# A change to a kernel

A Trainium2 kernel in Tile. Each change is traced through the code before it is run; then its result is given, and at the end why.

## The inputs

From the reference program:

~~~python
D_MODEL = 1024
BATCH = 1
SEQ = 1024
DEPTH = 1
N_MIXERS = 2
EPS = 1e-6
PLE_DIM = 256
SSD_EXPAND = 2
SSD_D_INNER = SSD_EXPAND * D_MODEL
SSD_HEAD_DIM = 64
SSD_N_HEADS = SSD_D_INNER // SSD_HEAD_DIM
SSD_N_GROUPS = 4
SSD_D_STATE = 128
SSD_CONV = 4
SSD_CHUNK = 128
SSD_CONV_DIM = SSD_D_INNER + 2 * SSD_N_GROUPS * SSD_D_STATE
SSD_IN_DIM = SSD_D_INNER + SSD_CONV_DIM + SSD_N_HEADS
SB_HEAD_DIM = 128
SB_N_HEADS = D_MODEL // SB_HEAD_DIM
SB_Q_BLOCK = 128
MOE_GROUPS = 8
MOE_EXPERTS_PER_GROUP = 8
MOE_EXPERTS = MOE_GROUPS * MOE_EXPERTS_PER_GROUP
MOE_TOP_K = 2
MOE_D_FF = 512
MOE_ROW_BLOCK = 128
N_SSD_LAYERS = (DEPTH + N_MIXERS - 1) // N_MIXERS
N_SB_LAYERS = DEPTH // N_MIXERS
kernel_name = "hybrid_ssd_stickbreaking_hmoe"
~~~

The reference program's inputs, by name, type and shape:

~~~text
x: float32 [1, 1024, 1024]
p: float32 [1, 1, 1024, 256]
ssd_norm: float32 [1, 1024]
ssd_w_in: float32 [1, 1024, 5152]
ssd_conv_w: float32 [1, 4, 3072]
ssd_conv_b: float32 [1, 3072]
ssd_dt_bias: float32 [1, 32]
ssd_a_log: float32 [1, 32]
ssd_d: float32 [1, 32]
ssd_gnorm: float32 [1, 2048]
ssd_w_out: float32 [1, 2048, 1024]
sb_norm: float32 [0, 1024]
sb_w_qkv: float32 [0, 1024, 3072]
sb_w_o: float32 [0, 1024, 1024]
moe_norm: float32 [1, 1024]
moe_w_rg: float32 [1, 1024, 8]
moe_b_rg: float32 [1, 8]
moe_w_re: float32 [1, 1024, 64]
moe_b_re: float32 [1, 64]
moe_w_gate: float32 [1, 64, 1024, 512]
moe_w_up: float32 [1, 64, 1024, 512]
moe_w_down: float32 [1, 64, 512, 1024]
ple_norm: float32 [1, 1024]
ple_w_gate: float32 [1, 1024, 1024]
ple_b_gate: float32 [1, 1024]
ple_w_proj: float32 [1, 256, 1024]
final_norm: float32 [1024]
~~~

## The kernel

This version passes the check below. Parts that the changes do not touch are left out, as marked.

~~~python
import math
from contextlib import ExitStack
import concourse.bass as bass
import concourse.tile as tile
from concourse import mybir
F32 = mybir.dt.float32
F32R = mybir.dt.float32r
BF = mybir.dt.bfloat16
I32 = mybir.dt.int32
U32 = mybir.dt.uint32
AF = mybir.ActivationFunctionType
OP = mybir.AluOpType
PSUM = bass.MemoryType.PSUM
DRAM = bass.MemoryType.DRAM
T, D = 1024, 1024
DI, NH, HD, NG, NS, Q = 2048, 32, 64, 4, 128, 128
NCH = T // Q
KD = D // 128
HT, HC = T // 2, NCH // 2
EPS = 1e-6
NE, NGR, EPG, FF = 64, 8, 8, 512
CAP, GCAP = 64, 256
PD = 256
NOROW = 1.0e6
RING = 7
def bcast_rows(ap, n, off, width, extra=None):
    return bass.AP(tensor=ap.tensor, offset=ap.offset + off, ap=[[0, n]] + (extra or []) + [[1, width]])
def r_(ap):
    return ap.bitcast(F32)
class K:
# ... lines 31 to 33 left out
    def pool(self, name, bufs=1, space=None, stack=None, **kw):
        if space is not None:
            kw["space"] = space
        return (stack or self.ctx).enter_context(self.tc.tile_pool(name=name, bufs=bufs, **kw))
    def rsqrt(self, out, ssq, n, tmp):
        nc = self.nc
        a, s, r = tmp
        nc.vector.tensor_scalar(a, ssq, 1.0 / n, EPS, op0=OP.mult, op1=OP.add)
        nc.scalar.activation(s, a, AF.Sqrt)
        nc.vector.reciprocal(r, s)
        nc.vector.tensor_mul(s, r, r)
        nc.vector.tensor_mul(s, s, a)
        nc.vector.tensor_scalar(s, s, -0.5, 1.5, op0=OP.mult, op1=OP.add)
        nc.vector.tensor_mul(out, r, s)
    def split(self, dst_h, dst_l, src):
        self.nc.scalar.activation(dst_h, src, AF.Copy)
        self.nc.vector.tensor_sub(dst_l, src, r_(dst_h))
    def consts(self):
# ... lines 52 to 56 left out
        self.ident = c.tile([128, 128], F32, name="ident")
        nc.vector.tensor_scalar(self.ident, jp, 0.0, None, op0=OP.is_equal)
# ... lines 59 to 61 left out
        self.ones = c.tile([128, 1], F32, name="ones")
        nc.vector.memset(self.ones, 1.0)
# ... lines 64 to 66 left out
        self.tris = c.tile([128, 128], BF, name="tris")
        nc.vector.tensor_scalar(self.tris, jp, 0.0, None, op0=OP.is_gt)
# ... lines 69 to 81 stand in the diff
        dsk = vec.tile([128, 16], F32, name="dsk")
        db = vec.tile([128, NH], F32, name="db")
        al = vec.tile([128, NH], F32, name="al")
        wd = vec.tile([128, KD, NH], F32, name="wd")
        wdh = vec.tile([128, KD, NH], F32R, name="wdh")
        wdl = vec.tile([128, KD, NH], F32R, name="wdl")
# ... lines 88 to 96 stand in the diff
        xTp = self.pool("xT", 1, **kw)
        w_in = a["w_in"].rearrange("(k p) c -> p k c", p=128)
        nc.sync.dma_start(g_bc, bcast_rows(a["ssd_norm"], 128, 0, D))
        def small_loads():
            nc.sync.dma_start(wd, w_in[:, :, 2 * DI + 1024:2 * DI + 1024 + NH])
            for t_, n in ((convw, "convw"), (convb, "convb"), (gn, "gnorm"), (dsk, "dskip")):
                nc.scalar.dma_start(t_, a[n])
            nc.scalar.dma_start(db, bcast_rows(a["dt_bias"], 128, 0, NH))
            nc.scalar.dma_start(al, bcast_rows(a["a_log"], 128, 0, NH))
            nc.scalar.activation(al, al, AF.Exp)
            self.split(wdh, wdl, wd)
# ... lines 108 to 116 stand in the diff
                nc.scalar.activation(xs, xt, AF.Square, accum_out=ss)
# ... lines 118 to 140 stand in the diff
            sh = [128, HC, NH]
# ... lines 142 to 147 stand in the diff
            nc.scalar.activation(e, e, AF.Exp)
            nc.vector.tensor_scalar(s, e, 2.0, None, op0=OP.add)
            nc.vector.reciprocal(s, s)
            nc.vector.tensor_mul(s, s, e)
            nc.vector.tensor_mul(q, s, s)
            nc.vector.tensor_scalar(e, q, 2.0 / 17, 2.0 / 15, op0=OP.mult, op1=OP.add)
            for n in (13, 11, 9, 7, 5, 3, 1):
                nc.vector.tensor_mul(e, e, q)
                nc.vector.tensor_scalar(e, e, 2.0 / n, None, op0=OP.add)
# ... lines 157 to 172 stand in the diff
            for i, c in enumerate(c0):
                nc.sync.dma_start(w[:, :, i * n:(i + 1) * n], w_in[:, :, c:c + n])
            return w
        def proj(w, i, x):
            wh = wsp.tile([128, KD, 128], F32R, name="wh")
            wl = wsp.tile([128, KD, 128], F32R, name="wl")
            self.split(wh, wl, w[:, :, i * 128:(i + 1) * 128])
            ps = self.ps_mm.tile([128, 512], F32, name="mm")
            mm3(ps, wh, wl, x)
            return ps
        def conv_tile(hf, w, i, x, m):
            raw = rawp.tile([128, 3 + HT], F32, name="raw")
            if hf == 0:
                nc.gpsimd.memset(raw[:, 0:3], 0.0)
            else:
                nc.gpsimd.tensor_copy(raw[:, 0:3], carry[:, m])
            ps = proj(w, i, x)
            nc.scalar.activation(raw[:, 3:], ps, AF.Copy)
            if hf == 0:
                nc.gpsimd.tensor_copy(carry[:, m], raw[:, HT:HT + 3])
            o = xbcp.tile([128, HT], F32, name="xbc")
            nc.scalar.activation(o, raw[:, 3:], AF.Identity, scale=convw[:, m, 3:4], bias=convb[:, m:m + 1])
            for j in range(3):
                nc.vector.scalar_tensor_tensor(o, raw[:, j:j + HT], convw[:, m, j:j + 1], o,
                                               op0=OP.mult, op1=OP.add)
            nc.scalar.activation(o, o, AF.Silu)
            return o
        def z_tile(w, i, x):
# ... lines 201 to 227 stand in the diff
                pxf = px.rearrange("p h d -> p (h d)")
                for j in range(4):
                    nc.tensor.transpose(pxf[:, j * 128:(j + 1) * 128], xT[j][:, cs], self.ident)
# ... lines 231 to 258 stand in the diff
                    nc.tensor.matmul(o, lhsT=xc[:, h], rhs=ac[:, h], start=True, stop=(cg == 0))
                    if cg:
                        nc.tensor.matmul(o, lhsT=state[:, h], rhs=ec[:, h], start=False, stop=True)
                if not last:
                    pst = self.ps_y.tile([128, 8, HD], F32, name="pst")
                    nc.tensor.matmul(pst, lhsT=bt, rhs=xd, start=True, stop=True)
                    if cg:
# ... lines 266 to 273 stand in the diff
                for j in range(4):
                    nc.vector.tensor_mul(yz[:, j], yz[:, j], zT[j][:, cs])
                yzs.append(yz)
# ... lines 277 to 309 stand in the diff
        self.meta = dp.tile([NGR * GCAP, 8], F32, name="meta")
        cp = self.pool("rc", 1, stack=st, reuse_waits="tile")
        fill = cp.tile([128, 16, 8], F32, name="fill")
        nc.gpsimd.memset(fill, 0.0)
        nc.gpsimd.memset(fill[:, :, 0:1], NOROW)
        nc.gpsimd.memset(fill[:, :, 1:3], -1.0)
        nc.gpsimd.dma_start(self.meta.rearrange("(p s) m -> p s m", p=128), fill)
        wr = cp.tile([128, KD, 72], F32, name="wr")
        nc.scalar.dma_start(wr[:, :, 0:8], a["w_rg"].rearrange("(k p) c -> p k c", p=128))
        nc.scalar.dma_start(wr[:, :, 8:72], a["w_re"].rearrange("(k p) c -> p k c", p=128))
        mg = cp.tile([128, KD], F32, name="mg")
        nc.scalar.dma_start(mg, a["moe_norm_kp"])
        for k in range(KD):
            nc.vector.tensor_scalar(wr[:, k], wr[:, k], mg[:, k:k + 1], None, op0=OP.mult)
# ... lines 324 to 336 stand in the diff
                    w = wp.tile([128, 2, D], F32, name="w")
                    nc.sync.dma_start(w, wo[:, k:k + 2])
                wh = wp.tile([128, D], F32R, name="wh")
# ... lines 340 to 364 stand in the diff
        nc.vector.tensor_reduce(cm[:, 0:1], pc[:, 0:8], axis=mybir.AxisListType.X, op=OP.max)
        nc.vector.tensor_reduce(cm[:, 1:2], pc[:, 8:72], axis=mybir.AxisListType.X, op=OP.max)
        nc.vector.tensor_scalar(cm[:, 2:3], cm[:, 0:1], float(GCAP), None, op0=OP.is_gt)
        nc.vector.scalar_tensor_tensor(cm[:, 3:4], cm[:, 1:2], float(CAP), cm[:, 2:3], op0=OP.is_gt, op1=OP.max)
        nc.vector.tensor_copy(self.flag[:, 0:1], cm[:, 3:4])
    def route(self, t, h, rp, pr_p, wr, rb, macc):
        nc = self.nc
        X = mybir.AxisListType.X
        def tl(name, w, dt=F32):
            return rp.tile([128, w], dt, name=name)
        me = tl("me", 8)
        u = tl("u", D)
        ss = tl("ss", 1)
# ... lines 378 to 383 stand in the diff
            for k in range(4):
                nc.tensor.transpose(pt[:, k], u[:, (k0 + k) * 128:(k0 + k + 1) * 128], self.ident)
            nc.scalar.activation(uT[:, k0:k0 + 4], pt, AF.Copy)
        pl = pr_p.tile([128, 72], F32, name="tp")
        for k in range(KD):
# ... lines 389 to 394 stand in the diff
        nc.vector.max_index(ix, mx, L[:, 0:8])
        gi = tl("gi", 1)
        nc.vector.tensor_copy(gi, ix[:, 0:1])
        nm = tl("nm", 1)
        nc.vector.tensor_scalar(nm, mx[:, 0:1], -1.0, None, op0=OP.mult)
        eg = tl("eg", 8)
        sg = tl("sg", 1)
# ... lines 402 to 407 stand in the diff
        em = rp.tile([128, NGR, EPG], F32, name="em")
        nc.vector.tensor_mul(em, L[:, 8:72].rearrange("p (g e) -> p g e", g=NGR),
                             og[:, :, None].to_broadcast([128, NGR, EPG]))
        es = tl("es", 8)
        nc.vector.tensor_reduce(es, em.rearrange("p g e -> p e g"), axis=X, op=OP.add)
# ... lines 413 to 427 left out
        nc.vector.tensor_scalar(g8, gi, float(EPG), None, op0=OP.mult)
        nc.vector.tensor_scalar(id_, ei, g8, None, op0=OP.add)
        oh = rp.tile([128, 2, NE], F32, name="oh")
        for k in range(2):
            nc.vector.tensor_scalar(oh[:, k], self.iota[:, 0:NE], id_[:, k:k + 1], None, op0=OP.is_equal)
        nc.vector.tensor_copy(M[:, 0:8], og)
        nc.vector.tensor_add(M[:, 8:72], oh[:, 0], oh[:, 1])
# ... lines 435 to 440 stand in the diff
            nc.tensor.matmul(pp, lhsT=self.onesb, rhs=macc, start=False, stop=True)
        nc.vector.tensor_add(macc, macc, M)
        pos = tl("pos", 4)
        scr = tl("scr", NE)
        nc.vector.scalar_tensor_tensor(scr[:, 0:8], og, 1.0, pp[:, 0:8], op0=OP.mult, op1=OP.mult,
                                       accum_out=pos[:, 0:1])
        for k in range(2):
            nc.vector.scalar_tensor_tensor(scr, oh[:, k], 1.0, pp[:, 8:72], op0=OP.mult, op1=OP.mult,
                                           accum_out=pos[:, 1 + k:2 + k])
        nc.vector.scalar_tensor_tensor(me[:, 1:3], ei, float(CAP), pos[:, 1:3], op0=OP.mult, op1=OP.add)
# ... lines 451 to 454 left out
        nc.vector.tensor_scalar(de[:, 0:1], pos[:, 0:1], float(GCAP), NOROW, op0=OP.is_ge, op1=OP.mult)
        nc.vector.scalar_tensor_tensor(de[:, 1:2], gi, float(GCAP), pos[:, 0:1], op0=OP.mult, op1=OP.add)
        di = tl("di", 1, I32)
# ... lines 458 to 466 stand in the diff
        nc.scalar.dma_start(wpp, a["ple_w_proj"].rearrange("(k p) c -> p k c", p=128))
        pn = cp.tile([128, KD], F32, name="pn")
        nc.scalar.dma_start(pn, a["ple_norm_kp"])
        bg = cp.tile([128, D], F32, name="bg")
        nc.scalar.dma_start(bg, bcast_rows(a["ple_b_gate"], 128, 0, D))
        fn = cp.tile([128, D], F32, name="fn")
        nc.scalar.dma_start(fn, bcast_rows(a["final_norm"], 128, 0, D))
        mgp = cp.tile([128, KD], F32, name="mgp")
        nc.scalar.dma_start(mgp, a["moe_norm_pk"])
        for k in range(KD):
            nc.gpsimd.tensor_scalar(wpg[:, k], wpg[:, k], pn[:, k:k + 1], 1.0, op0=OP.mult, op1=OP.mult)
# ... lines 478 to 484 stand in the diff
            nc.gpsimd.memset(hg, 0.0)
            self.hgs.append(hg)
# ... lines 487 to 493 stand in the diff
        hgs, pgs, ring = self.hgs, self.pgs, self.ring
        kw = dict(stack=sa, reuse_waits="tile")
        gp = self.pool("gp", 1, **kw)
        wk = self.pool("wk2", 1, **kw)
        ps1 = self.pool("psb", 1, PSUM, sa, reuse_waits="tile")
        ps2 = self.pool("psc", 2, PSUM, sa, reuse_waits="tile")
# ... lines 500 to 502 left out
        def half(src, e, k0, n):
            w = ring.tile([128, 2048], F32, name="w")
            w3 = w.rearrange("p (k f) -> p k f", k=n)
# ... lines 506 to 516 stand in the diff
                nc.gpsimd.indirect_dma_start(out=hg[:, i], out_offset=None, in_=self.hd, in_offset=off,
                                             bounds_check=T - 1, oob_is_err=False)
                nc.gpsimd.indirect_dma_start(out=pg[:, i], out_offset=None, in_=a["p"], in_offset=off,
                                             bounds_check=T - 1, oob_is_err=False)
            G[g] = (m, ix, hg, pg)
        def prep(g):
            m, ix, hg, pg = G[g]
            S = gp.tile([128, 2, 512], F32R, name="S")
            ST = gp.tile([128, 2, 4, 128], F32R, name="ST", bufs=2)
# ... lines 526 to 535 stand in the diff
                nc.vector.tensor_scalar(s1, self.iota, m[:, i, 2:3], None, op0=OP.is_equal)
                nc.vector.tensor_add(S[:, i], s0, s1)
# ... lines 538 to 547 stand in the diff
                                     start=(i == 0), stop=(i == 1))
            nc.vector.tensor_copy(gw, pw)
            yield
            for k0 in range(0, KD, 2):
                uh, ul = [], []
                for i in range(2):
                    src = hg[:, i].rearrange("q (p k) -> q k p", k=KD)[:, k0:k0 + 2]
                    h_ = wk.tile([128, 2, 128], F32R, name="uh", bufs=4)
                    l_ = wk.tile([128, 2, 128], F32R, name="ul", bufs=4)
                    nc.scalar.activation(h_, src, AF.Copy, scale=m[:, i, 5:6])
                    nc.vector.scalar_tensor_tensor(l_, src, m[:, i, 5:6], r_(h_), op0=OP.mult, op1=OP.subtract)
                    uh.append(h_)
                    ul.append(l_)
                for k in range(2):
                    px = ps2.tile([128, 512], F32, name="pc")
                    for i in range(2):
                        nc.tensor.matmul(px, lhsT=uh[i][:, k], rhs=S[:, i], start=(i == 0), stop=False)
                        nc.tensor.matmul(px, lhsT=ul[i][:, k], rhs=S[:, i], start=False, stop=(i == 1))
                    nc.scalar.activation(XT[:, k0 + k], px, AF.Copy, scale=mgp[:, k0 + k:k0 + k + 1])
                yield
        def mm2(ps, xt, w, n, k0, K, cs=slice(None)):
# ... lines 569 to 576 left out
        def up(g, j, which):
            src, name = ((wg, "pgate"), (wu, "pup"))[which]
            e = g * EPG + 2 * j
            ps = ps1.tile([128, 512], F32, name=name)
# ... lines 581 to 597 left out
            pt = ps1.tile([128, 4, 128], F32, name="pt")
# ... lines 599 to 604 left out
        def down(g, j):
# ... lines 606 to 608 left out
            for k0 in (0, 2):
                w = [half(wd, e + b, k0, 2) for b in range(2)]
                for hf in range(2):
                    mm2(py[hf], lambda k, b: hT[:, k, 64 * b:64 * b + 64], w, 2, k0, 4,
                        slice(hf * 512, hf * 512 + 512))
                if k0 == 0:
                    yield
            for hf in range(2):
                cs = slice(hf * 512, hf * 512 + 512)
                yh = wk.tile([128, 512], F32R, name="yh")
                yl = wk.tile([128, 512], F32R, name="yl")
                self.split(yh, yl, py[hf])
                for i in range(2):
                    pc = ps2.tile([128, 512], F32, name="pc")
                    nc.tensor.matmul(pc, lhsT=ST[:, i, j], rhs=yh, start=True, stop=False)
                    nc.tensor.matmul(pc, lhsT=ST[:, i, j], rhs=yl, start=False, stop=True)
                    nc.vector.tensor_add(hg[:, i, cs], hg[:, i, cs], pc)
# ... lines 626 to 644 stand in the diff
            pT = wk.tile([128, 2, 128], F32, name="pT")
            nc.scalar.activation(pT, pt, AF.Copy)
            yield
            for hf in range(2):
                cs = slice(hf * 512, hf * 512 + 512)
                pq = psq.tile([128, 512], F32, name="pq")
                for k in range(KD):
                    nc.tensor.matmul(pq, lhsT=vT[:, k], rhs=wpg[:, k, cs], start=(k == 0), stop=(k == KD - 1))
                    if k % 2:
                        yield
                gt = wk.tile([128, 512], F32, name="gt")
                nc.vector.tensor_add(gt, pq, bg[:, cs])
# ... lines 657 to 669 left out
        def ple_g(g, i):
            m, ix, hg, pg = G[g][:4]
            return ple(hg[:, i], pg[:, i], lambda v: nc.gpsimd.indirect_dma_start(
                out=self.out, out_offset=bass.IndirectOffsetOnAxis(ap=ix[:, i:i + 1], axis=0), in_=v, in_offset=None,
                bounds_check=T - 1, oob_is_err=False))
        def chain(*gens):
            for x in gens:
                yield from x
        def steps(g):
            yield from up(g, 0, 0)
            yield from up(g, 0, 1)
            for j in range(1, 4):
                yield from up(g, j, 0)
                yield from down(g, j - 1)
# ... lines 684 to 700 stand in the diff
                next(nxt, None)
            for _ in nxt:
                pass
        for _ in chain(ple_g(NGR - 1, 0), ple_g(NGR - 1, 1)):
            pass
        sa.close()
        s2.close()
        self.general(ple, mgp)
    def all(self):
        self.consts()
        tail, sa = ExitStack(), ExitStack()
        ps = ExitStack()
# ... lines 713 to 725 stand in the diff
        tail.close()
    def general(self, ple, mgp):
        nc, tc, a = self.nc, self.tc, self.a
        over = nc.values_load(self.flag[:, 0:1], min_val=0, max_val=1)
        with tc.If(over != 0):
            st = ExitStack()
# ... lines 732 to 742 stand in the diff
                self.rsqrt(ss, ss, D, tmp)
                nc.vector.tensor_scalar(v, hs[:, t], ss, None, op0=OP.mult)
                vk = v.rearrange("q (p k) -> q k p", k=KD)
                for k in range(KD):
                    pt = ps2.tile([128, 128], F32, name="pc")
                    nc.tensor.transpose(pt, vk[:, k], self.ident)
# ... lines 749 to 755 stand in the diff
                    nc.sync.dma_start(w, a[n].rearrange("e (p k) f -> e p (k f)", k=r)[bass.ds(e, 1)]
                                      .rearrange("o p f -> (o p) f"))
                    ws.append(w.rearrange("p (k f) -> p k f", k=r))
                for t in range(8):
                    pg = ps.tile([128, 512], F32, name="fpg")
                    pu = ps.tile([128, 512], F32, name="fpu")
# ... lines 762 to 765 left out
                    sg = bp.tile([128, 512], F32, name="fsg")
# ... lines 767 to 769 left out
                    pt = ps2.tile([128, 4, 128], F32, name="pc")
# ... lines 771 to 774 left out
                    for hf in range(2):
                        cs = slice(hf * 512, hf * 512 + 512)
# ... lines 777 to 818 left out
~~~

## The check

Each version is built for the chip and then run in the instruction-level simulator with its race detector on. The run must end, and the outputs must be finite and agree with the reference within bounds. A version can fail by a data race, a semaphore race, a deadlock, NaN or inf, wrong values, a read of memory that it has not written, or a refusal by the build. The simulator fills memory that was never written with NaN and refuses most reads of bytes that still belong to an earlier tile. Tile gives a tile its slot at its first write; tiles of one tag take their slots in the order in which the code first writes them, while other ready work may be reordered; a deadlock over slots is found when the kernel is built.

## Change 1, to the kernel above

~~~diff
--- before.py
+++ after.py
@@ -69,13 +69,13 @@
         self.onesb = c.tile([128, 128], BF, name="onesb")
         nc.vector.memset(self.onesb, 1.0)
         self.flag = c.tile([1, 4], I32, name="flag")
-        self.gd = c.tile([128, 8, NE], F32, name="gd")
-    def ssd(self, st):
+    def ssd(self, left, right):
         nc, tc, a = self.nc, self.tc, self.a
         self.yn = self.pool("yn_d", space=DRAM).tile([DI, T], F32, name="yn")
         acd = self.pool("ac_d", space=DRAM).tile([NH, T], F32, name="acd")
-        kw = dict(stack=st, reuse_waits="tile")
-        vec = self.pool("vec", **kw)
+        kw = dict(stack=left, reuse_waits="tile")
+        kr = dict(stack=right, reuse_waits="tile", side="right")
+        vec = self.pool("vec", **kr)
         convw = vec.tile([128, 24, 4], F32, name="convw")
         convb = vec.tile([128, 24], F32, name="convb")
         gn = vec.tile([128, 16], F32, name="gn")
@@ -88,9 +88,9 @@
         g_bc = vec.tile([128, D], F32, name="g_bc")
         carry = vec.tile([128, 24, 3], F32, name="carry")
         stc = [vec.tile([128, 8, HD], F32, name=f"stc{g}") for g in range(NG)]
-        wk = self.pool("wk", 2, **kw)
-        xbcp = self.pool("xbc", 14, **kw)
-        zp = self.pool("zp", 8, **kw)
+        wk = self.pool("wk", 2, **kr)
+        xbcp = self.pool("xbc", 14, **kr)
+        zp = self.pool("zp", 8, **kr)
         rawp = self.pool("raw", 3, **kw)
         wraw = self.pool("wraw", 3, **kw)
         wsp = self.pool("wsp", 2, **kw)
@@ -108,9 +108,11 @@
         def x_half(hf):
             xh = xTp.tile([128, KD, HT], F32R, name="xh")
             xl = xTp.tile([128, KD, HT], F32R, name="xl")
-            for i in range(HC):
+            X[hf] = xh, xl
+            rows = []
+            def stats(i):
                 t = hf * HC + i
-                xt = wk.tile([128, D], F32, name="ac")
+                xt = wk.tile([128, D], F32, name="ac", bufs=3)
                 nc.sync.dma_start(xt, a["x"][t * 128:(t + 1) * 128, :])
                 xs = wk.tile([128, D], F32, name="ec")
                 ss = wk.tile([128, 1], F32, name="ss")
@@ -118,23 +120,32 @@
                 rs = wk.tile([128, 1], F32, name="rs1")
                 self.rsqrt(rs, ss, D, [wk.tile([128, 1], F32, name=f"tm{n}") for n in range(3)])
                 nc.vector.scalar_tensor_tensor(xs, xt, rs, g_bc, op0=OP.mult, op1=OP.mult)
+                rows.append(xs)
+            stats(0)
+            yield
+            stats(1)
+            yield
+            for i in range(HC):
                 ts = slice(i * 128, (i + 1) * 128)
                 for k0 in range(0, KD, 4):
                     pt = self.ps_tp.tile([128, 4, 128], F32, name="tp")
                     for k in range(4):
-                        nc.tensor.transpose(pt[:, k], xs[:, (k0 + k) * 128:(k0 + k + 1) * 128], self.ident)
+                        nc.tensor.transpose(pt[:, k], rows[i][:, (k0 + k) * 128:(k0 + k + 1) * 128], self.ident)
                     self.split(xh[:, k0:k0 + 4, ts], xl[:, k0:k0 + 4, ts], pt)
-            return xh, xl
+                if i + 2 < HC:
+                    stats(i + 2)
+                yield
         def mm3(ps, wh, wl, x):
             for k in range(KD):
                 nc.tensor.matmul(ps, lhsT=wh[:, k], rhs=x[0][:, k], start=(k == 0), stop=False)
                 nc.tensor.matmul(ps, lhsT=wh[:, k], rhs=x[1][:, k], start=False, stop=False)
                 nc.tensor.matmul(ps, lhsT=wl[:, k], rhs=x[0][:, k], start=False, stop=(k == KD - 1))
-        def step_sizes(hf, x):
+        def step_sizes(hf):
             dT = wk.tile([NH, HT], F32, name="dT", bufs=1)
             ps = self.ps_mm.tile([128, 512], F32, name="mm")
-            mm3(ps[:NH], wdh, wdl, x)
+            mm3(ps[:NH], wdh, wdl, X[hf])
             nc.scalar.activation(dT, ps[:NH], AF.Copy)
+            yield
             pt = self.ps_tp.tile([128, HC, NH], F32, name="tp")
             for c in range(HC):
                 nc.tensor.transpose(pt[:, c], dT[:, c * Q:(c + 1) * Q], self.ident[:NH, :NH])
@@ -142,6 +153,7 @@
             v, e, s, q = (wk.tile(sh, F32, name=n, bufs=1) for n in ("dv", "de", "ds", "dq"))
             dt_s = wk.tile(sh, F32, name="dt_s")
             acs = wk.tile(sh, F32, name="acs")
+            SZ[hf] = dt_s, acs
             nc.vector.tensor_add(v, pt, db[:, None, :].to_broadcast(sh))
             nc.vector.tensor_scalar(e, v, -1.0, None, op0=OP.mult)
             nc.vector.tensor_tensor(e, e, v, op=OP.min)
@@ -157,16 +169,18 @@
             nc.vector.tensor_mul(e, e, s)
             nc.vector.scalar_tensor_tensor(dt_s, v, 0.0, e, op0=OP.max, op1=OP.add)
             nc.vector.scalar_tensor_tensor(q, dt_s, -1.0, al[:, None, :].to_broadcast(sh), op0=OP.mult, op1=OP.mult)
+            yield
             pa = self.ps_tp.tile(sh, F32, name="tp")
             nc.tensor.matmul(pa, lhsT=self.tri, rhs=q, start=True, stop=True)
             nc.vector.tensor_copy(acs, pa)
+            yield
             pt = self.ps_tp.tile([NH, HC, 128], F32, name="tp")
             for c in range(HC):
                 nc.tensor.transpose(pt[:, c], acs[:, c], self.ident)
             aT = wk.tile([NH, HT], F32, name="aT", bufs=1)
             nc.scalar.activation(aT, pt, AF.Copy)
             nc.sync.dma_start(acd[:, hf * HT:(hf + 1) * HT], aT)
-            return dt_s, acs
+            yield
         def load(*c0):
             w = wraw.tile([128, KD, 256], F32, name="w")
             n = 256 // len(c0)
@@ -201,27 +215,36 @@
             o = zp.tile([128, HT], F32, name="z")
             nc.scalar.activation(o, proj(w, i, x), AF.Silu)
             return o
-        def project(hf, g, x):
+        def project(hf, g):
+            x = X[hf]
             w = load(2 * DI + g * 128, 2 * DI + 512 + g * 128)
+            xT, zT = [], []
             bT = conv_tile(hf, w, 0, x, 16 + g)
+            yield
             cT = conv_tile(hf, w, 1, x, 20 + g)
-            xT, zT = [], []
+            U[hf, g] = bT, cT, xT, zT
+            yield
             for j in range(2):
                 w = load(DI + g * 512 + j * 256)
-                xT += [conv_tile(hf, w, i, x, 4 * g + 2 * j + i) for i in range(2)]
+                for i in range(2):
+                    xT.append(conv_tile(hf, w, i, x, 4 * g + 2 * j + i))
+                    yield
             for j in range(2):
                 w = load(g * 512 + j * 256)
-                zT += [z_tile(w, i, x) for i in range(2)]
-            return bT, cT, xT, zT
-        def scan(hf, g, dt_s, acs, bT, cT, xT, zT):
-            state = stc[g] if hf else None
+                for i in range(2):
+                    zT.append(z_tile(w, i, x))
+                    yield
+        def scan(hf, g):
             hs = slice(8 * g, 8 * g + 8)
+            V = {"state": stc[g] if hf else None}
             yzs = []
-            ms = wk.tile([128, HC], F32, name="ms")
-            for c in range(HC):
+            sqs = wk.tile([128, HC, Q], F32, name="sqs")
+            def front(c):
+                dt_s, acs = SZ[hf]
+                bT, cT, xT, zT = U[hf, g]
                 cg = hf * HC + c
                 cs = slice(c * Q, (c + 1) * Q)
-                ac = wk.tile([128, 8, Q], F32, name="ac")
+                ac = wk.tile([128, 8, Q], F32, name="ac", bufs=3)
                 nc.sync.dma_start(ac, bass.AP(tensor=acd.tensor, offset=acd[8 * g:8 * g + 1, cg * Q:cg * Q + 1].offset,
                                               ap=[[0, 128], [T, 8], [1, Q]]))
                 px = self.ps_tp.tile([128, 8, HD], F32, name="tp")
@@ -231,28 +254,39 @@
                 pb = self.ps_tp.tile([128, 2, 128], F32, name="tp")
                 nc.tensor.transpose(pb[:, 0], bT[:, cs], self.ident)
                 nc.tensor.matmul(pb[:, 1], lhsT=bT[:, cs], rhs=cT[:, cs], start=True, stop=True)
+                ec = wk.tile([128, 8, Q], F32, name="ec")
+                nc.scalar.activation(ec, ac, AF.Exp)
+                for h in range(8):
+                    nc.vector.tensor_scalar(ac[:, h], ac[:, h], acs[:, c, 8 * g + h:8 * g + h + 1], 0.0,
+                                            op0=OP.subtract, op1=OP.min)
+                nc.scalar.activation(ac, ac, AF.Exp)
                 xc = wk.tile([128, 8, HD], F32, name="xc")
                 nc.vector.tensor_mul(xc, px, dt_s[:, c, hs][:, :, None].to_broadcast([128, 8, HD]))
                 bt = wk.tile([128, 128], F32, name="bt")
                 nc.scalar.activation(bt, pb[:, 0], AF.Copy)
                 cbm = wk.tile([128, 128], F32, name="cbm")
                 nc.vector.tensor_mul(cbm, pb[:, 1], self.tri)
-                ec = wk.tile([128, 8, Q], F32, name="ec")
-                nc.scalar.activation(ec, ac, AF.Exp)
-                for h in range(8):
-                    nc.vector.tensor_scalar(ac[:, h], ac[:, h], acs[:, c, 8 * g + h:8 * g + h + 1], 0.0,
-                                            op0=OP.subtract, op1=OP.min)
-                nc.scalar.activation(ac, ac, AF.Exp)
+                ed = wk.tile([128, 8], F32, name="ed")
+                xd = None
+                if cg < NCH - 1:
+                    nc.gpsimd.tensor_copy(ed, ec[:, :, Q - 1])
+                    xd = wk.tile([128, 8, HD], F32, name="xd")
+                    nc.vector.tensor_mul(xd, xc, ac[:, :, Q - 1:Q].to_broadcast([128, 8, HD]))
+                if cg:
+                    nc.gpsimd.tensor_mul(ec, ec, cT[:, cs][:, None, :].to_broadcast([128, 8, Q]))
+                nc.vector.tensor_mul(ac, ac, cbm[:, None, :].to_broadcast([128, 8, Q]))
+                V[c] = ac, ec, xc, bt, ed, xd
+            def back(c):
+                bT, cT, xT, zT = U[hf, g]
+                ac, ec, xc, bt, ed, xd = V.pop(c)
+                cg = hf * HC + c
+                cs = slice(c * Q, (c + 1) * Q)
+                state = V["state"]
                 last = cg == NCH - 1
                 if not last:
-                    xd = wk.tile([128, 8, HD], F32, name="xd")
-                    nc.vector.tensor_mul(xd, xc, ac[:, :, Q - 1:Q].to_broadcast([128, 8, HD]))
                     sn = stc[g] if c == HC - 1 else wk.tile([128, 8, HD], F32, name="st")
                     if cg:
-                        nc.vector.tensor_mul(sn, state, ec[:, :, Q - 1:Q].to_broadcast([128, 8, HD]))
-                nc.vector.tensor_mul(ac, ac, cbm[:, None, :].to_broadcast([128, 8, Q]))
-                if cg:
-                    nc.gpsimd.tensor_mul(ec, ec, cT[:, cs][:, None, :].to_broadcast([128, 8, Q]))
+                        nc.vector.tensor_mul(sn, state, ed[:, :, None].to_broadcast([128, 8, HD]))
                 py = self.ps_y.tile([128, 4, Q], F32, name="py")
                 for h in range(8):
                     o = py[64 * (h % 2):64 * (h % 2) + 64, h // 2]
@@ -266,8 +300,8 @@
                         nc.vector.tensor_add(sn, sn, pst)
                     else:
                         nc.vector.tensor_copy(sn, pst)
-                    state = sn
-                yz = wk.tile([128, 4, Q], F32, name="yz", bufs=5)
+                    V["state"] = sn
+                yz = wk.tile([128, 4, Q], F32, name="yz", bufs=6)
                 for j in range(4):
                     nc.vector.scalar_tensor_tensor(yz[:, j], xT[j][:, cs], dsk[:, 4 * g + j:4 * g + j + 1],
                                                    py[:, j], op0=OP.mult, op1=OP.add)
@@ -277,33 +311,67 @@
                 sq = wk.tile([128, 4, Q], F32, name="sq", bufs=1)
                 nc.scalar.activation(sq, yz, AF.Square)
                 nc.gpsimd.tensor_add(sq[:, 0:2], sq[:, 0:2], sq[:, 2:4])
-                nc.gpsimd.tensor_add(sq[:, 0], sq[:, 0], sq[:, 1])
-                pm = self.ps_tp.tile([128, 1], F32, name="tp")
-                nc.tensor.matmul(pm, lhsT=sq[:, 0], rhs=self.ones, start=True, stop=True)
-                nc.vector.tensor_copy(ms[:, c:c + 1], pm)
-            rs = wk.tile([128, HC], F32, name="rs")
-            self.rsqrt(rs, ms, 512, [wk.tile([128, HC], F32, name=f"nt{i}") for i in range(3)])
-            pr = self.ps_tp.tile([128, HC, 128], F32, name="tp")
-            for c in range(HC):
-                nc.tensor.transpose(pr[:, c], rs[:, c:c + 1].to_broadcast([128, 128]), self.ident)
-            for c in range(HC):
-                cg = hf * HC + c
-                for j in range(4):
-                    nc.vector.scalar_tensor_tensor(yzs[c][:, j], yzs[c][:, j], gn[:, 4 * g + j:4 * g + j + 1],
-                                                   pr[:, c], op0=OP.mult, op1=OP.mult)
-                nc.sync.dma_start(
-                    self.yn[g * 512:(g + 1) * 512, cg * Q:(cg + 1) * Q].rearrange("(j p) t -> p j t", p=128), yzs[c])
-        xs_ = [x_half(0), None]
+                nc.gpsimd.tensor_add(sqs[:, c], sq[:, 0], sq[:, 1])
+            def norm():
+                pm = self.ps_tp.tile([128, HC], F32, name="tp")
+                for c in range(HC):
+                    nc.tensor.matmul(pm[:, c:c + 1], lhsT=sqs[:, c], rhs=self.ones, start=True, stop=True)
+                rs = wk.tile([128, HC], F32, name="rs")
+                self.rsqrt(rs, pm, 512, [wk.tile([128, HC], F32, name=f"nt{i}") for i in range(3)])
+                V["rs"] = rs
+            def store():
+                pr = self.ps_tp.tile([128, HC, 128], F32, name="tp")
+                for c in range(HC):
+                    nc.tensor.transpose(pr[:, c], V["rs"][:, c:c + 1].to_broadcast([128, 128]), self.ident)
+                for c in range(HC):
+                    cg = hf * HC + c
+                    for j in range(4):
+                        nc.vector.scalar_tensor_tensor(yzs[c][:, j], yzs[c][:, j], gn[:, 4 * g + j:4 * g + j + 1],
+                                                       pr[:, c], op0=OP.mult, op1=OP.mult)
+                    nc.sync.dma_start(
+                        self.yn[g * 512:(g + 1) * 512, cg * Q:(cg + 1) * Q].rearrange("(j p) t -> p j t", p=128),
+                        yzs[c])
+            return front, back, norm, store
+        X, SZ, U = {}, {}, {}
+        for _ in x_half(0):
+            pass
         small_loads()
-        pend = None
-        for hf in range(2):
-            sizes = step_sizes(hf, xs_[hf])
-            for g in range(NG):
-                tiles = project(hf, g, xs_[hf])
-                if hf == 0 and g == NG - 1:
-                    xs_[1] = x_half(1)
-                scan(hf, g, *sizes, *tiles)
-    def out_router(self, st):
+        sizes = step_sizes(0)
+        prev, before = None, None
+        units = [(hf, g) for hf in range(2) for g in range(NG)]
+        for hf, g in units:
+            plan = {}
+            def at(t, f, *args):
+                plan.setdefault(t, []).append((f, args))
+            if g == 0:
+                for t in (1, 3, 5, 7):
+                    at(t, next, sizes, None)
+            if before:
+                at(0, before[3])
+            if prev:
+                front, back, norm, store = prev
+                for t, f, c in ((0, front, 0), (1, front, 1), (2, back, 0), (3, front, 2), (4, back, 1),
+                                (5, front, 3), (6, back, 2), (8, back, 3)):
+                    at(t, f, c)
+                at(9, norm)
+            if hf == 0 and g == NG - 1:
+                xg = x_half(1)
+                at(7, next, xg)
+                at(8, next, xg)
+            for t, _ in enumerate(project(hf, g)):
+                for f, args in plan.get(t, ()):
+                    f(*args)
+            before, prev = prev, scan(hf, g)
+            if hf == 0 and g == NG - 1:
+                for _ in xg:
+                    pass
+                sizes = step_sizes(1)
+        front, back, norm, store = prev
+        plan = {0: [before[3], lambda: front(0)], 1: [lambda: front(1)], 3: [lambda: back(0)], 5: [lambda: front(2)],
+                6: [lambda: back(1)], 8: [lambda: front(3)], 9: [lambda: back(2)], 11: [lambda: back(3)],
+                13: [norm], 15: [store]}
+        return lambda k: [f() for f in plan.get(k, ())]
+    def out_router(self, st, tail, after_tail):
         nc, tc, a = self.nc, self.tc, self.a
         dp = self.pool("hd_p", space=DRAM)
         self.hd = dp.tile([T, D], F32, name="hd")
@@ -324,13 +392,32 @@
         rb = cp.tile([128, 72], F32, name="rb")
         nc.scalar.dma_start(rb[:, 0:8], bcast_rows(a["b_rg"], 128, 0, 8))
         nc.scalar.dma_start(rb[:, 8:72], bcast_rows(a["b_re"], 128, 0, 64))
+        self.gd = cp.tile([128, 8, NE], F32, name="gd")
+        self.gdd = dp.tile([128, 8, NE], F32, name="gdd")
         macc = cp.tile([128, 72], BF, name="macc")
         nc.vector.memset(macc, 0.0)
         wp = self.pool("wo", 2, stack=st, reuse_waits="tile")
         rp = self.pool("rt", 2, stack=st, reuse_waits="tile")
         po_p, pr_p = self.ps_mm, self.ps_tp
         wo = a["w_out"].rearrange("(k p) c -> p k c", p=128)
-        for t0, n in ((0, 2), (2, 2), (4, 2), (6, 2)):
+        def route_all(t0, po):
+            for i, p in enumerate(po):
+                t = t0 + i
+                h = rp.tile([128, D], F32, name="h")
+                nc.sync.dma_start(h, a["x"][t * 128:(t + 1) * 128])
+                for hf in range(2):
+                    cs = slice(hf * 512, hf * 512 + 512)
+                    nc.vector.tensor_add(h[:, cs], h[:, cs], p[hf])
+                nc.sync.dma_start(self.hd[t * 128:(t + 1) * 128], h)
+                hs[t] = h
+            gens = [self.route(t0 + i, hs[t0 + i], rp, pr_p, wr, rb, macc) for i in range(len(po))]
+            for _ in zip(*gens):
+                yield
+            yield
+        hs = {}
+        side = iter(())
+        for n_, t0 in enumerate((0, 2, 4, 6)):
+            n = 2
             po = [[po_p.tile([128, 512], F32, name="mm") for _ in range(2)] for _ in range(n)]
             for k in range(16):
                 if k % 2 == 0:
@@ -340,25 +427,28 @@
                 wl = wp.tile([128, D], F32R, name="wl")
                 self.split(wh, wl, w[:, k % 2])
                 y = wp.tile([128, 256], F32, name="y", bufs=3)
-                nc.scalar.dma_start(y[:, :n * 128], self.yn[k * 128:(k + 1) * 128, t0 * 128:(t0 + n) * 128])
+                nc.scalar.dma_start(y, self.yn[k * 128:(k + 1) * 128, t0 * 128:(t0 + n) * 128])
                 yh = wp.tile([128, 256], F32R, name="yh")
                 yl = wp.tile([128, 256], F32R, name="yl")
-                self.split(yh[:, :n * 128], yl[:, :n * 128], y[:, :n * 128])
+                self.split(yh, yl, y)
                 for i in range(n):
                     for hf in range(2):
                         cs, ts = slice(hf * 512, hf * 512 + 512), slice(i * 128, i * 128 + 128)
                         nc.tensor.matmul(po[i][hf], lhsT=yh[:, ts], rhs=wh[:, cs], start=(k == 0), stop=False)
                         nc.tensor.matmul(po[i][hf], lhsT=yh[:, ts], rhs=wl[:, cs], start=False, stop=False)
                         nc.tensor.matmul(po[i][hf], lhsT=yl[:, ts], rhs=wh[:, cs], start=False, stop=(k == 15))
-            for i in range(n):
-                t = t0 + i
-                h = rp.tile([128, D], F32, name="h")
-                nc.sync.dma_start(h, a["x"][t * 128:(t + 1) * 128])
-                for hf in range(2):
-                    cs = slice(hf * 512, hf * 512 + 512)
-                    nc.vector.tensor_add(h[:, cs], h[:, cs], po[i][hf])
-                nc.sync.dma_start(self.hd[t * 128:(t + 1) * 128], h)
-                self.route(t, h, rp, pr_p, wr, rb, macc)
+                if n_ == 0:
+                    tail(k)
+                next(side, None)
+            if n_ == 0:
+                after_tail()
+            for _ in side:
+                pass
+            side = route_all(t0, po)
+            next(side)
+        for _ in side:
+            pass
+        nc.scalar.dma_start(self.gdd, self.gd)
         pc = pr_p.tile([1, 72], F32, name="tp")
         nc.tensor.matmul(pc, lhsT=self.onesb[:, 0:1], rhs=macc, start=True, stop=True)
         cm = rp.tile([1, 4], F32, name="cm")
@@ -378,6 +468,7 @@
         nc.scalar.activation(u, h, AF.Square, accum_out=ss)
         self.rsqrt(me[:, 5:6], ss, D, [tl(f"rt{i}", 1) for i in range(3)])
         nc.vector.tensor_scalar(u, h, me[:, 5:6], None, op0=OP.mult)
+        yield
         uT = rp.tile([128, KD, 128], F32, name="uT", bufs=1)
         for k0 in (0, 4):
             pt = pr_p.tile([128, 4, 128], F32, name="tp")
@@ -389,6 +480,7 @@
             nc.tensor.matmul(pl, lhsT=uT[:, k], rhs=wr[:, k], start=(k == 0), stop=(k == KD - 1))
         L = tl("L", 72)
         nc.vector.tensor_add(L, pl, rb)
+        yield
         mx = tl("mx", 8)
         ix = tl("ix", 8, U32)
         nc.vector.max(mx, L[:, 0:8])
@@ -402,6 +494,7 @@
         nc.scalar.activation(eg, L[:, 0:8], AF.Exp, bias=nm, accum_out=sg)
         gw = tl("gw", 1)
         nc.vector.reciprocal(gw, sg)
+        yield
         M = tl("M", 72, BF)
         og = tl("og", 8)
         nc.vector.tensor_scalar(og, self.iota[:, 0:8], gi, None, op0=OP.is_equal)
@@ -435,6 +528,7 @@
         gt = tl("gt", NE)
         nc.vector.tensor_scalar(gt, oh[:, 1], me[:, 4:5], None, op0=OP.mult)
         nc.vector.scalar_tensor_tensor(self.gd[:, t], oh[:, 0], me[:, 3:4], gt, op0=OP.mult, op1=OP.add)
+        yield
         pp = pr_p.tile([128, 72], F32, name="tp")
         nc.tensor.matmul(pp, lhsT=self.tris, rhs=M, start=True, stop=(t == 0))
         if t:
@@ -458,9 +552,10 @@
         nc.vector.tensor_add(di, de[:, 0:1], de[:, 1:2])
         nc.gpsimd.indirect_dma_start(out=self.meta, out_offset=bass.IndirectOffsetOnAxis(ap=di[:, 0:1], axis=0),
                                      in_=me, in_offset=None, bounds_check=NGR * GCAP - 1, oob_is_err=False)
+        yield
     def moe_weights(self, st):
         nc, a = self.nc, self.a
-        cp = self.pool("mc", 1, stack=st, reuse_waits="tile")
+        cp = self.pool("mc", 1, stack=st, reuse_waits="tile", side="right")
         wpg = cp.tile([128, KD, D], F32, name="wpg")
         nc.scalar.dma_start(wpg, a["ple_w_gate"].rearrange("(k p) c -> p k c", p=128))
         wpp = cp.tile([128, 2, D], F32, name="wpp")
@@ -478,7 +573,7 @@
         self.pl = (wpg, wpp, bg, fn, mgp)
     def moe_buffers(self, st):
         nc = self.nc
-        hp = self.pool("hgp", 1, stack=st, reuse_waits="tile")
+        hp = self.pool("hgp", 1, stack=st, reuse_waits="tile", side="right")
         self.hgs, self.pgs = [], []
         for i in range(3):
             hg = hp.tile([128, 2, D], F32, name=f"hg{i}")
@@ -487,7 +582,7 @@
             pg = hp.tile([128, 2, PD], F32, name=f"pg{i}")
             nc.gpsimd.memset(pg, 0.0)
             self.pgs.append(pg)
-        self.ring = self.pool("ring", RING, stack=st, reuse_waits="tile")
+        self.ring = self.pool("ring", RING, stack=st, reuse_waits="tile", side="right")
     def moe(self, s2, sa):
         nc, tc, a = self.nc, self.tc, self.a
         wpg, wpp, bg, fn, mgp = self.pl
@@ -506,11 +601,12 @@
             nc.sync.dma_start(w3, src[e, :, k0:k0 + n])
             return w3
         G = {}
+        mall = gp.tile([128, 2 * NGR, 8], F32, name="mall")
+        nc.scalar.dma_start(mall, self.meta.rearrange("(i p) c -> p i c", p=128))
+        iall = gp.tile([128, 2 * NGR], I32, name="iall")
+        nc.vector.tensor_copy(iall, mall[:, :, 0])
         def fetch(g):
-            m = gp.tile([128, 2, 8], F32, name="m", bufs=3)
-            nc.scalar.dma_start(m, self.meta[g * GCAP:(g + 1) * GCAP].rearrange("(i p) c -> p i c", p=128))
-            ix = gp.tile([128, 2], I32, name="ix", bufs=3)
-            nc.vector.tensor_copy(ix, m[:, :, 0])
+            m, ix = mall[:, 2 * g:2 * g + 2], iall[:, 2 * g:2 * g + 2]
             hg, pg = hgs[g % 3], pgs[g % 3]
             for i in range(2):
                 off = bass.IndirectOffsetOnAxis(ap=ix[:, i:i + 1], axis=0)
@@ -526,10 +622,9 @@
             gw = gp.tile([128, 4], F32, name="gw", bufs=2)
             XT = gp.tile([128, KD, 512], F32, name="XT")
             G[g] += (ST, gw, XT)
-            pw = ps1.tile([128, 4], F32, name="pt")
             Sw = []
             for i in range(2):
-                s0 = wk.tile([128, 512], F32, name="s0")
+                s0 = wk.tile([128, 512], F32, name="gt")
                 s1 = wk.tile([128, 512], F32, name="s1")
                 sw = wk.tile([128, 512], F32, name="sw", bufs=2)
                 nc.vector.tensor_scalar(s0, self.iota, m[:, i, 1:2], None, op0=OP.is_equal)
@@ -538,10 +633,13 @@
                 nc.vector.tensor_scalar(s1, s1, m[:, i, 4:5], None, op0=OP.mult)
                 nc.vector.scalar_tensor_tensor(sw, s0, m[:, i, 3:4], s1, op0=OP.mult, op1=OP.add)
                 Sw.append(sw)
+            yield
+            for i in range(2):
                 pt = ps2.tile([128, 4, 128], F32, name="pc")
                 for j in range(4):
                     nc.tensor.transpose(pt[:, j], r_(S[:, i, j * 128:(j + 1) * 128]), self.ident)
                 nc.scalar.activation(ST[:, i], pt, AF.Copy)
+            pw = ps1.tile([128, 4], F32, name="pt")
             for j in range(4):
                 for i in range(2):
                     nc.tensor.matmul(pw[:, j:j + 1], lhsT=Sw[i][:, j * 128:(j + 1) * 128], rhs=self.ones,
@@ -626,19 +724,19 @@
             yield
         def ple(h, p, store, wk=wk, ps2=ps2, psq=None):
             psq = psq or ps1
-            v = wk.tile([128, D], F32, name="v")
-            ss = wk.tile([128, 2], F32, name="ss")
+            v = wk.tile([128, D], F32, name="v", bufs=2)
+            ss = wk.tile([128, 2], F32, name="ss", bufs=2)
             tmp = [wk.tile([128, 1], F32, name=f"n{i}") for i in range(3)]
             nc.scalar.activation(v, h, AF.Square, accum_out=ss[:, 0:1])
             self.rsqrt(ss[:, 0:1], ss[:, 0:1], D, tmp)
             nc.vector.tensor_scalar(v, h, ss[:, 0:1], None, op0=OP.mult)
+            yield
             vT = wk.tile([128, KD, 128], F32, name="vT")
             for k0 in (0, 4):
                 pt = ps2.tile([128, 4, 128], F32, name="pc")
                 for k in range(4):
                     nc.tensor.transpose(pt[:, k], v[:, (k0 + k) * 128:(k0 + k + 1) * 128], self.ident)
                 nc.scalar.activation(vT[:, k0:k0 + 4], pt, AF.Copy)
-            yield
             pt = ps2.tile([128, 2, 128], F32, name="pc")
             for k in range(2):
                 nc.tensor.transpose(pt[:, k], p[:, k * 128:(k + 1) * 128], self.ident)
@@ -684,17 +782,22 @@
                 yield from up(g, j, 1)
         fetch(0)
         fetch(1)
-        for _ in prep(0):
+        nxt = prep(0)
+        for _ in nxt:
             pass
         for g in range(NGR):
             fill = chain(ple_g(g - 1, 0), ple_g(g - 1, 1)) if g else iter(())
+            nxt = prep(g + 1) if g + 1 < NGR else iter(())
             for n, _ in enumerate(steps(g)):
                 next(fill, None)
+                if n in (8, 20):
+                    next(fill, None)
+                if n in (16, 21):
+                    next(nxt, None)
             for _ in fill:
                 pass
             if g + 2 < NGR:
                 fetch(g + 2)
-            nxt = prep(g + 1) if g + 1 < NGR else iter(())
             next(nxt, None)
             next(nxt, None)
             for _ in down(g, 3):
@@ -713,13 +816,14 @@
         self.ps_mm = self.pool("ps_mm", 4, PSUM, ps)
         self.ps_tp = self.pool("ps_tp", 2, PSUM, ps)
         self.ps_y = self.pool("ps_y", 1, PSUM, ps)
-        self.ssd(sa)
+        s2, right = ExitStack(), ExitStack()
+        rest = self.ssd(sa, right)
         sa.close()
-        self.moe_weights(tail)
-        s2 = ExitStack()
-        self.moe_buffers(s2)
-        sa = ExitStack()
-        self.out_router(sa)
+        def after():
+            right.close()
+            self.moe_weights(tail)
+            self.moe_buffers(s2)
+        self.out_router(sa, rest, after)
         sa.close()
         ps.close()
         self.moe(s2, sa)
@@ -732,11 +836,13 @@
             bp = self.pool("fb", 1, stack=st)
             ps = self.pool("fps", 1, PSUM, st)
             ps2 = self.pool("fps2", 2, PSUM, st)
+            gd = bp.tile([128, 8, NE], F32, name="fgd")
+            nc.sync.dma_start(gd, self.gdd)
             hs = bp.tile([128, 8, D], F32, name="hs")
             uT = bp.tile([128, KD, T], F32, name="fuT")
             nc.sync.dma_start(hs, self.hd.rearrange("(t p) c -> p t c", p=128))
             for t in range(8):
-                v = bp.tile([128, D], F32, name="v")
+                v = bp.tile([128, D], F32, name="fv")
                 ss = bp.tile([128, 1], F32, name="fss")
                 tmp = [bp.tile([128, 1], F32, name=f"n{i}") for i in range(3)]
                 nc.scalar.activation(v, hs[:, t], AF.Square, accum_out=ss)
@@ -749,7 +855,7 @@
                     nc.scalar.activation(uT[:, k, t * 128:(t + 1) * 128], pt, AF.Copy, scale=mgp[:, k:k + 1])
             with tc.For_i(0, NE, 1) as e:
                 ge = bp.tile([128, 8], F32, name="ge")
-                nc.vector.tensor_copy(ge, self.gd[:, :, bass.ds(e, 1)].rearrange("p t o -> p (t o)"))
+                nc.vector.tensor_copy(ge, gd[:, :, bass.ds(e, 1)].rearrange("p t o -> p (t o)"))
                 ws = []
                 for n, r in (("w_gate", KD), ("w_up", KD), ("w_down", 4)):
                     w = bp.tile([128, 4096], F32, name="f" + n)
~~~

### Trace

1. Hunks in order.
   - `gd` leaves the constants.
   - `ssd` takes two stacks. `vec`, `wk`, `xbc` and `zp` go to side "right"; `raw`, `wraw`, `wsp` and `xT` stay left.
   - `x_half`, `step_sizes` and `project` become generators. Tag `ac` gets 3 slots.
   - `scan` is cut into `front`, `back`, `norm` and `store`, with new tags `sqs` and `ed`, and `yz` at 6 slots.
   - The driver gains `plan`; the last unit's scan runs inside `out_router`.
   - `out_router` gains `route_all`, `side` and the DRAM tile `gdd`; `route` yields 5 times.
   - `mc`, `hgp` and `ring` go right.
   - `moe` reads `mall` and `iall` once, `s0` shares tag `gt`, and `prep` yields earlier.
   - `ple` gives `v` and `ss` 2 slots and moves one yield.
   - `general` loads `fgd` and renames `v` to `fv`.

2. Driver trips. `project` yields at t=0 (bT), 1 (cT), 2-5 (xT), 6-9 (zT), so `at(9, norm)` is reached.
   - Unit 0: the four `next(sizes, None)` at 1, 3, 5, 7 run all of `step_sizes`, including `SZ[hf] = dt_s, acs` and the write of `acd`. The first `front` comes at t=0 of unit 1, so both exist.
   - Unit 4: `step_sizes(1)` fills `SZ[1]` while `scan(0, 3)` reads `SZ[0]`. `dt_s` and `acs` have two slots each, so both stay live.
   - Last: after unit 7, `before` is scan 6 and `prev` is scan 7. `rest` runs store 6 at k=0, then front 0, 1, back 0, front 2, back 1, front 3, back 2, back 3, norm at 13 and store at 15. Nothing is dropped.

3. Can slots of `wk` form a cycle? The order is F0 F1 B0 F2 B1 F3 B2 B3, so at most two fronts are open; `ec`, `xc`, `bt`, `cbm`, `xd` and `ed` have two slots. `xbc` holds 6+6=12 of 14. `zp` holds 4+4=8 of 8, and the next four are first written at t=6 of the unit after, when back 3 is long past. The four `yz` of a unit leave at t=0 through `before[3]`, before the next back at t=2. `st` needs state and successor, two slots.

4. `x_half(1)` shares `ac` and `ec` with scan 2. At t=7 open `ec` tiles are front 3's and the new `xs`. At t=8 the plan holds `back(3)` first, because `prev`'s entries are appended before `xg`'s, so its slot frees before `stats(1)`. Then `rows[0]` is transposed before `stats(2)`, and `rows[1]` before `stats(3)`. `xh` and `xl` have one slot, but their first writes follow unit 3's last projection, since `for _ in xg` comes after the `project` loop. No cycle.

5. Data in `front` and `back`. Is `ed` taken before `ec` changes? `nc.gpsimd.tensor_copy(ed, ec[:, :, Q - 1])` precedes the in-place `gpsimd.tensor_mul(ec, ec, ...)`. Both touch `ec`, so Tile makes the multiplication wait for the copy. `xd` reads `ac` before the multiplication by `cbm`, as before. For cg=7 `ed` is allotted but neither written nor read, because `back` reads it only under `if not last`. State passes through `V["state"]`; hf=0, c=3 writes `stc[g]`, and hf=1, c=0 reads it.

6. `norm`: four matmuls with `start=True` go to columns 0..3 of one bank. The Trainium skill's page on PSUM says the first flag clears bits, not data, and none of these accumulates, so finished columns survive. `rsqrt` reads `pm` once, as a single PSUM input of VectorE. In `back` GpSimd touches only `sq` and `sqs`, in SBUF. `store` has `pr` as its only PSUM operand.

7. PSUM total: `mm` 4, `tp` 2, `py` and `pst` 2, making 8 banks. During t0=0 the four `mm` slots are `po`; the tail uses only `tp`, `py` and `pst`, and `side` is empty then, so no cycle.

8. Does `out_router` read `yn` too early? t0=0 and 2 read columns 0..511, last stored at t=0 of unit 5. Columns 512..1023 are first read at t0=4, after `tail(15)`. `raw`, `wraw` and `wsp` are closed by then, but no tail function calls `load` or `proj`; `U`, `stc`, `gn` and `dsk` lie on the right stack, closed only in `after`.

9. `route_all`: its first `next` adds both `p` pairs to `h` before the next `po` is made. `zip` drives two `route` generators segment by segment. Each `tp` tile is consumed before its yield (`uT` and `L`, then `pos`), and `uT` is used inside one segment. The segment with `pp` and `tensor_add(macc, macc, M)` runs whole for t, then for t+1, so counts stay exact. The last `zip` stop leaves generator 1 at its final yield, with nothing behind it. At most two `h`, `M` and `me` are live, and `side` is drained before the next pair. `gdd` is written from `gd` after all eight.

10. Space in the projection phase, bytes per partition. Right: `vec` 16512, `wk` about 62080, `xbc` 28672, `zp` 16384, together 123648. Left: `raw` about 6240, `wraw` 24576, `wsp` 16384, `xT` 32768, together 79968. Sum 203616. Visible or implied constants add about 4160: 207776 against about 212,800. Some constants are in left-out lines, so the margin is about 5 KiB less those. Router phase: the same tiles as before live together, with `gd` merely moved, so growth is zero. MoE phase: `mall` and `iall` against `m` and `ix` is +288, `v` +4096, `ss` about +32, `s0` -2048, `gd` -2048, about +320. Its total cannot be formed from the printed lines, nor can that of `general`.

11. Stack order on the right: `vec`..`zp` close, then `mc` (tail), then `hgp` and `ring` (s2). `s2.close()` precedes `tail.close()`. Left pools are independent.

12. `moe`: `mall` row block i=2g+i matches the old slice of `GCAP`=256 rows. It is read after all scatters to `self.meta`, and `fill` covers unused rows. `prep(g+1)` at n=16 needs `G[g+1]`, fetched at trip g-1 or at the start. `fetch(g+2)` overwrites buffer (g-1)%3 only after `fill` is drained. `XT` has one slot, first rewritten after `steps(g)` ends, and the printed part of `down` reads `hT`, not `XT`. `ST` and `gw` have two.

13. Can the shared `gt` deadlock? If `ple` holds `gt` across a yield while `prep` writes `s0`, it would. Lines 657 to 669 are left out, and so are yields in `up`. The printed yields of `ple` are 2 before hf 0 and 4 per half. Supposing one more after each half gives 12. At n=16, 18 resumptions have passed, so the second `ple` stands at its 6th yield, before `gt` is written. The extra steps at 8 and 20 fit that alignment, but it rests on unseen lines. `pw` is consumed by `gw` before its yield.

14. `general`: `fgd` has shape [128, 8, 64], as `gdd`; `fv` no longer mixes slot counts with `v` in `ple`. `ge` reads the loaded copy.

15. No printed line leads to a failure. The riskiest new access is tag `gt` shared between `prep` and a suspended `ple`. Next is the `ec` slot for `stats(1)`, closed by `back(3)` standing first at t=8. What remains is space in the unseen parts. The forecast is a pass.

Verdict before the run: it passes the check (chance of passing: 78 in 100).

### Result

The version passed the check.

## Why change 1 passed

A near version deadlocked:

~~~text
DeadlockException: Deadlock detected!
Tile me_6962 (needed by I-7261, InstIota from kernel.py::547) is waiting for a slot of tag 'me' (without tag= or offset=, a tile's tag is its name) of pool 'rt' (bufs=2); all of that tag's slots are held by me_6373, me_6388.
Tile tp_6479 (needed by I-6480, InstMatmult from kernel.py::481) is waiting for a slot of tag 'tp' (without tag= or offset=, a tile's tag is its name) of pool 'ps_tp' (bufs=2); all of that tag's slots are held by tp_6445, tp_6451.
[cut]
~~~

From that version to this one:

~~~diff
--- before.py
+++ after.py
@@ -476,5 +476,4 @@
                 nc.tensor.transpose(pt[:, k], u[:, (k0 + k) * 128:(k0 + k + 1) * 128], self.ident)
             nc.scalar.activation(uT[:, k0:k0 + 4], pt, AF.Copy)
-        yield
         pl = pr_p.tile([128, 72], F32, name="tp")
         for k in range(KD):
~~~

The place that the near version breaks is `route`, now run in pairs by `for _ in zip(*gens)`. `uT` has `bufs=1`, and `ps_tp` has two slots of tag `tp`. In this version no yield stands between `nc.scalar.activation(uT[:, k0:k0 + 4], pt, AF.Copy)` and the `pl` matmuls. The first route's `pl` therefore stands before the second route's transposes in the order of tag `tp`, so its reads of `uT` can always finish.

The near version has a `yield` there. The second route's two transpose tiles then come before the first route's `pl` in the order of tag `tp`. Their copies need the single `uT`, which is freed only by the first route's `pl` matmuls, and `pl` waits for a `tp` slot. The message shows the `pl` side: `tp_6479`, needed by the InstMatmult `I-6480`, waits while `tp_6445` and `tp_6451` hold both slots. These are likely the second route's transposes. The `uT` wait is not in the printed part. The `me` line, with `me_6373` and `me_6388` held, is likely a later route blocked behind the stuck pair. The rule is the stated one: tiles of a tag are first written in code order, and slot deadlocks are found at build.

On a chip. No chip run of this version is shown, and a pass in the simulator leaves that open.

The trace in hindsight. The forecast was right. Step 9 decided it: "`uT` is used inside one segment" is exactly what the near version breaks. Its other clause, that each `tp` tile is consumed before its yield, holds in the near version too and would not have caught the fault.

Step 10 is false in "the same tiles as before live together". During `t0=0` the router pools stand beside `vec`, `wk`, `xbc` and `zp`, 123648 bytes, where `mc`, `hgp` and `ring` stood before, about 137300 bytes. No growth follows, but for another reason.

Step 13 rested on left-out lines and a supposed yield count, and step 15 ranked `gt` as the riskiest place, while the near run failed in `route`, with `pl` waiting for a `tp` slot. Step 13's "it would" is also too strong: a tile held across a yield only makes the next tile of its tag wait, and a deadlock needs the holder's release to depend on that waiting tile, which no printed line shows for `gt`. Step 10's projection total also leaned on unseen constants. The pass settles the space doubt and the `gt` doubt for this version.

To carry over. When a function becomes a generator and two copies advance in lockstep, check each yield for a single-slot tile left unread across it, and whether the other copy can take every PSUM slot that the release of that tile needs.
